# Hybrid attention and gated-recurrence layer with a Strassen-style feed-forward block

A Trainium2 kernel in Tile, and a series of changes to it. Each change is traced through the code, then its result is given.

The kernel takes 2048 tokens in two halves of 1024 and runs attention, a gated recurrence, the output projection and a gated feed-forward block, with float32 operands split into a rounded part and a remainder for TensorE. `gate_up` stores combinations of the activations into DRAM tiles held by `Act`, and `down` multiplies them with combined weights as the seven entries of `PRODUCTS`. Six of these are split a second time by `STEPS`, eight jobs each, which needs the sums `t1`, `t2`, `t3` and `t4` of the blocks t11, t21, t12 and t22. Results gather in the SBUF tiles `H` (tokens 512 to 1023 of a half) and `L` (tokens 0 to 511), are squared into a `Stats` accumulator, scaled by `finish` and sent to `out`. Dependencies tracked on tiles, the slot counts of each tag and some `issue_after` edges order the engines and DMAs.

## The inputs

The reference program's inputs, by name, type and shape:

~~~text
x: float32 [1, 2048, 1024]
norm_mix_w: float32 [1, 1024]
w_in: float32 [1, 1024, 2816]
b_attn: float32 [1, 768]
lb_logits: float32 [2, 512]
hg_norm_w: float32 [1, 128]
sinks: float32 [1, 8]
w_out: float32 [1, 1024, 1024]
norm_ffn_w: float32 [1, 1024]
w_gate: float32 [1, 1024, 2816]
w_up: float32 [1, 1024, 2816]
conv_w: float32 [1, 3, 2816]
conv_b: float32 [1, 2816]
w_down: float32 [1, 2816, 1024]
final_norm_w: float32 [1024]
~~~

## The kernel

This version passes the check below. Parts that the changes do not touch are left out, as marked.

~~~python
import math
from contextlib import ExitStack, contextmanager
import concourse.bass as bass
import concourse.tile as tile
from concourse import mybir
from concourse._compat import with_exitstack
F32 = mybir.dt.float32
F32R = mybir.dt.float32r
U32 = mybir.dt.uint32
I32 = mybir.dt.int32
AF = mybir.ActivationFunctionType
ALU = mybir.AluOpType
AX = mybir.AxisListType
PSUM = bass.MemoryType.PSUM
P = 128
D = 1024
KT = D // P
S = 2048
HALF = 1024
NH = S // HALF
TT = HALF // P
NB = HALF // 512
HG = 4
ATT_J = 4
HD = 64
FF = 2816
FT = FF // P
EPS = 1e-6
KG = 5
REST = FT // 2 - 2 * KG
QUADS = ["A11", "A12", "A21", "A22"]
PRODUCTS = [("P3", "S4", "B22", 1), ("P1", "A11", "B11", 1), ("P6", "S2", "T2", -1), ("P5", "S1", "T1", -1),
            ("P7", "S3", "T3", 1), ("P2", "A12", "B21", 1), ("P4", "A22", "T4", -1)]
TWICE = ("P3", "P1", "P6", "P5", "P7", "P2")
LATE = ("B21",)
STEPS = [("X", "t11", "w11", 1), ("Y", "t1", "s1", 1), ("X", "t2", "s2", -1), ("Y", "t22", "s4", 1),
         ("X", "t3", "s3", 1), ("Z", "t21", "w12", -1), ("V", None, None, 1), ("W", "t4", "w22", 1)]
BEHIND = {1: {0: 1}, 2: {0: "pu", 2: "po", 5: "pot"}}
LEVELS = [1, 2, 4, 8, 16, 32, 64]
NEG = -1.0e30
UT = 7
RAW = 3
GB = 3
WARM = 9
TAIL_WARM = 7
LV = 4
ORDER = """
H0 A0 H0 W0 V0 H0 G0 H0 A0 A0 H0 H0 H1 H0 H1 H1 H1 A0 A1 A0 G1 A1 A1 H1 H1 A1 A1 H2 H1 A2 H2 H2 H2 A2 H3 G2 A2 H2 A2 H2 A2 H2 A3 H3 H3 H3 A3 A3 H3 S A3 H3 A3 H3
"""
SPLIT = (0, 4, 1, 5, 2, 6)
@with_exitstack
def hymba_layer(ctx: ExitStack, tc: tile.TileContext, a: dict, out: bass.AP):
    nc = tc.nc
    def pool(name, bufs=1, space=None, stack=ctx, **kw):
        if space is not None:
            kw["space"] = space
        return stack.enter_context(tc.tile_pool(name=name, bufs=bufs, **kw))
    cp = pool("const")
    sp = pool("small", bufs=2)
    sp.tile([P, 48], F32, name="pad", bufs=1)
# ... lines 61 to 69 left out
    def ps(kind, name):
        return spaces[kind].tile([P, 512], F32, tag=kind, name=name)
    aux = ("hg", "at")
    def halves():
        return [(b, slice(b * 512, (b + 1) * 512)) for b in range(NB)]
    nmw = cp.tile([P, KT], F32, name="nmw")
    warm, eps = [t[:, i:i + 1] for t in [cp.tile([P, 2], F32, name="warm")] for i in range(2)]
    battn = cp.tile([P, 6], F32, name="battn")
    bq = cp.tile([P, ATT_J], F32, name="bq")
    hgw = cp.tile([P, 1], F32, name="hgw")
    lbm = cp.tile([P, HG], F32, name="lbm")
    nc.scalar.dma_start(nmw, a["norm_mix_w"])
    ones = cp.tile([P, P], F32, name="ones")
    nc.vector.memset(ones, 1.0)
    nc.gpsimd.memset(eps, EPS)
    ones_r = cp.tile([P, P], F32R, name="ones_r")
    nc.vector.memset(ones_r.bitcast(F32), 1.0)
    ident = cp.tile([P, P], F32, name="ident")
    nc.gpsimd.memset(ident, 1.0)
    nc.gpsimd.affine_select(out=ident, in_=ident, compare_op=ALU.is_equal, fill=0.0,
                            base=0, pattern=[[-1, P]], channel_multiplier=1)
    def without_use(bank, n, behind=None):
        with tc.issue_after(behind.ins) if behind else ExitStack():
            for _ in range(n):
                nc.tensor.matmul(bank[:, 0:P], ones, ones, start=True, stop=True)
    without_use(ps("at", "idle"), WARM)
    state = cp.tile([P, HG, P], F32, name="state")
    nc.vector.memset(state, 0.0)
    kc = cp.tile([P, 2, P], F32R, name="kcarry")
    vc = cp.tile([P, P], F32, name="vcarry")
    halo = cp.tile([P, FT, 2], F32, name="halo")
# ... lines 101 to 104 left out
    def constants():
        C.own = cp.tile([P, P], F32, name="own")
        C.ownT = cp.tile([P, P], F32, name="ownT")
        C.prevT = cp.tile([P, P], F32, name="prevT")
# ... lines 109 to 113 left out
        for m in LEVELS[:5]:
            t = cp.tile([P, 64], F32, tag="mask64", name="mask64", bufs=1)
# ... lines 116 to 121 left out
            C.lmask[m] = cp.tile([P, 16], F32, name=f"lmask{m}")
            nc.vector.tensor_reduce(C.lmask[m], t.rearrange("p (i t) -> p t i", i=4), axis=AX.X, op=ALU.add)
        C.ident = cp.tile([P, 32], F32, name="ident32")
# ... lines 125 to 129 left out
        C.sinkb = cp.tile([P, ATT_J, 2], F32, name="sinkb")
        nc.sync.dma_start(C.sinkb.rearrange("p j k -> p (j k)"), a["sinks"].to_broadcast([P, 8]))
        C.nfw = cp.tile([P, KT], F32, name="nfw")
        nc.sync.dma_start(C.nfw, a["norm_ffn_w"])
        C.fnw = cp.tile([P, KT], F32, name="fnw")
        nc.sync.dma_start(C.fnw, a["final_norm_w"])
        C.cw = cp.tile([P, FT, 4], F32, name="cw")
        nc.sync.dma_start(C.cw, a["conv"])
        lbl = cp.tile([P, 2, HG], F32, name="lbl")
        nc.sync.dma_start(lbl, a["lb_logits"])
        nc.vector.tensor_tensor(lbm, lbl[:, 0], lbl[:, 1], op=ALU.max)
        lbe = cp.tile([P, 2, HG], F32, name="lbe")
# ... lines 142 to 145 left out
        C.lb = cp.tile([P, HG], F32, name="lb")
        nc.vector.tensor_tensor(C.lb, lbe[:, 0], lbm, op=ALU.mult)
        C.omlb = cp.tile([P, HG], F32, name="omlb")
        nc.vector.tensor_scalar(C.omlb, C.lb, -1.0, 1.0, op0=ALU.mult, op1=ALU.add)
    def rsqrt(ss, n, scale, keep=None, table=False):
        ms = sp.tile([P, n], F32, tag=f"ms{n}", name="ms")
        nc.vector.tensor_scalar(ms, ss, -0.5 * scale, -0.5 * EPS, op0=ALU.mult, op1=ALU.add)
        y = sp.tile([P, n], F32, tag=f"y{n}{keep}", name="y")
# ... lines 154 to 159 left out
        t = sp.tile([P, n], F32, tag=f"t{n}", name="t")
# ... lines 161 to 165 left out
    def raw4(src):
        t = wp.tile([P, D], F32, tag="raw", name="raw", bufs=RAW)
        if src is not None:
            nc.sync.dma_start(t, src)
        return t
    def prep(src, slots=False):
        raw = raw4(src)
        hi, lo = [hp.tile([P, D], F32R, tag="m", name=f"w{t}", bufs=KT) if slots else
                  wp.tile([P, D], F32R, tag=t, name=f"w{t}", bufs=2) for t in ("hi", "lo")]
        nc.scalar.copy(hi, raw)
        nc.vector.tensor_tensor(lo, raw, hi.bitcast(F32), op=ALU.subtract)
        return hi, lo
# ... lines 178 to 195 left out
    def new_x():
        return (xp.tile([P, HALF], F32R, tag="xh", name="XH", bufs=KT),
                xp.tile([P, HALF], F32R, tag="xl", name="XL", bufs=KT))
    def split(src, w=None, eng=None, dst=None):
        h, l = dst or new_x()
        if w is None:
            nc.scalar.copy(h, src)
            (eng or nc.vector).tensor_tensor(l, src, h.bitcast(F32), op=ALU.subtract)
        else:
            nc.scalar.activation(h, src, AF.Identity, scale=w)
            nc.vector.scalar_tensor_tensor(l, src, w, h.bitcast(F32), op0=ALU.mult, op1=ALU.subtract)
        return h, l
    class Stats:
        def __init__(self, acc, sq=None, k=0):
            self.acc, self.sq, self.k, self.last = acc, sq, k, None
        def halves(self):
            n = self.acc.shape[-1] // 2
            return [Stats(self.acc[:, i * n:(i + 1) * n], self.sq, self.k) for i in range(2)]
        def square(self, src):
            t = self.acc if self.k == 0 else self.sq()[:, 0:src.shape[-1]] if self.sq else src
            r = nc.scalar.activation(t, src, AF.Square)
            self.k += 1
            if self.k > 1:
                self.last = nc.vector.tensor_tensor(self.acc, self.acc, t, op=ALU.add)
            return r
        def add(self, src, apart=False):
            if apart:
                t = self.sq()[:, 0:src.shape[-1]]
                nc.scalar.activation(t, src, AF.Square)
                return t
            self.square(src)
            return self.last
        def inverse(self, keep, last=None):
            n = self.acc.shape[-1]
            nt = n // P
# ... lines 231 to 245 left out
        def column(self):
            n = self.acc.shape[-1]
            rs = self.rs = sp.tile([P, n // P], F32, tag="rs", name="rs")
            row = dp.tile([1, n], F32, name="row")
            nc.sync.dma_start(row, self.acc[0:1])
            nc.sync.dma_start(rs, row.rearrange("o (c t) -> (o t) c", t=P))
        def everywhere(self, part, kinds, two=False):
            n = self.acc.shape[-1]
            for b in range(n // 512):
                a = self.acc[:, b * 512:(b + 1) * 512]
                s = ps(kinds[b % 2], "psum")
                if two:
                    hi, lo = part("hi", F32R), part("lo", F32R)
                    split_into(hi, lo, a)
                    nc.tensor.matmul(s, ones_r, hi, start=True, stop=False)
                    nc.tensor.matmul(s, ones_r, lo, start=False, stop=True)
                else:
                    marks["psum"] = nc.tensor.matmul(s, ones, a, start=True, stop=True)
                y, t = part("y"), part("t")
                nc.scalar.activation(y, s, AF.Abs_reciprocal_sqrt, scale=1.0 / D, bias=eps)
                nc.vector.tensor_scalar(a, s, -0.5 / D, -0.5 * EPS, op0=ALU.mult, op1=ALU.add)
                nc.scalar.activation(t, y, AF.Square)
                nc.vector.tensor_tensor(t, t, a, op=ALU.mult)
                nc.vector.scalar_tensor_tensor(a, t, 1.5, y, op0=ALU.add, op1=ALU.mult)
        def total(self, part, kind, last=None):
            a = self.acc
            n = a.shape[-1]
            s = ps(kind, "psum")[:, 0:n]
            y, t = part("y")[:, 0:n], part("t")[:, 0:n]
            more = last is not None
            marks["psum"] = nc.tensor.matmul(s, ones, a, start=True, stop=not more, skip_group_check=more)
            if more:
                nc.tensor.matmul(s, ones, last, start=False, stop=True, skip_group_check=True)
            nc.scalar.activation(y, s, AF.Abs_reciprocal_sqrt, scale=1.0 / D, bias=eps)
            nc.vector.tensor_scalar(a, s, -0.5 / D, -0.5 * EPS, op0=ALU.mult, op1=ALU.add)
            nc.scalar.activation(t, y, AF.Square)
            nc.vector.tensor_tensor(t, t, a, op=ALU.mult)
            nc.vector.scalar_tensor_tensor(a, t, 1.5, y, op0=ALU.add, op1=ALU.mult)
        def spread(self, bank=None):
            n = self.acc.shape[-1]
            w = min(n, 512)
            for b in range(n // w):
                pb = ps(aux[b % 2 if bank is None else bank], "pinv")[:, 0:w]
                marks["pinv"] = nc.tensor.matmul(pb, ones, self.acc[:, b * w:(b + 1) * w], start=True, stop=True)
                if bank is not None:
                    return pb
                nc.scalar.copy(self.acc[:, b * w:(b + 1) * w], pb)
    def inv_tile():
        return xp.tile([P, HALF], F32, tag="inv", name="invb", bufs=1)
    def slot(name):
        return hp.tile([P, HALF], F32, tag="m", name=name, bufs=KT)
    def load(hf, X, stage):
        st = Stats(inv_tile())
        for kt in range(KT):
            x = stage()
            X.append(new_x())
            nc.sync.dma_start(x, a["xT"][kt, :, hf * HALF:(hf + 1) * HALF])
            split(x, nmw[:, kt:kt + 1], dst=X[kt])
            st.add(x)
            yield st
    def cut(h, l, src, c):
        r = nc.scalar.copy(h[:, c], src[:, c])
        nc.vector.tensor_tensor(l[:, c], src[:, c], h[:, c].bitcast(F32), op=ALU.subtract)
        return r
    def head(X):
        st = Stats(inv_tile())
        raw = [raw4(None) for _ in range(3)]
        W = [tuple(wp.tile([P, D], F32R, tag=t, name=f"w{t}", bufs=2) for t in ("hi", "lo")) for _ in range(2)]
# ... lines 314 to 316 left out
        def part_of(i, c, queue=nc.sync):
            queue.dma_start(raw[i][:, c], a["w_att"][ATT_J + i][:, c])
# ... lines 319 to 331 left out
        def turn(f, *args):
            with tc.issue_after(on_act[-1].ins) if on_act else ExitStack():
                on_act.append(f(*args))
        def tile_of_x(kt):
            X.append(new_x())
            for c in [h for _, h in halves()] if kt == 0 else [slice(0, HALF)]:
                turn(split_w, xt[kt][:, c], nmw[:, kt:kt + 1], [t[:, c] for t in X[kt]])
                if kt == 0 and c.start == 0:
                    turn(cut, *W[0], raw[0], k0)
        def split_w(src, w, dst):
            h, l = dst
            r = nc.scalar.activation(h, src, AF.Identity, scale=w)
            nc.vector.scalar_tensor_tensor(l, src, w, h.bitcast(F32), op0=ALU.mult, op1=ALU.subtract)
            return r
# ... lines 346 to 371 left out
        F = tuple(hp.tile([P, D], F32R, tag="m", name=f"w{t}", bufs=KT) for t in ("hi", "lo"))
# ... lines 373 to 384 left out
    def first_unit(X, i, then={}, kind="mm"):
        return unit(a["w_att"][ATT_J + i], X, "kv", kind=kind, then=then)
    def rows(kv):
        return slice(kv * HD, (kv + 1) * HD)
    def att_keys(hf, kv, invb, p):
        KS = p.tile([P, 2, P + HALF], F32R, name="KS")
        V = p.tile([P, 1 + TT, P], F32, name="V")
# ... lines 392 to 394 left out
        kT, vT = [p.tile([P, HALF], F32, tag="t4", name=n, bufs=2) for n in ("kT", "vT")]
# ... lines 396 to 414 left out
    def attend(hf, j, X, invb, KS, V, mix, p):
# ... lines 416 to 422 left out
        for g in range(NB):
            sc = p.tile([P, 2, 4, P], F32, tag="sc", name="sc", bufs=2)
            gs = slice(g * 512, (g + 1) * 512)
            for kv in range(2):
                r, other = rows(kv), rows(1 - kv)
                qh, ql = [p.tile([P, 512], F32R, tag="pp", name=n, bufs=4) for n in ("qh", "ql")]
# ... lines 429 to 452 left out
            m = p.tile([P, 2, 4], F32, tag="mx", name="m", bufs=2)
# ... lines 454 to 457 left out
            es = p.tile([P, 2, 4], F32, tag="es", name="es", bufs=2)
            nc.vector.tensor_tensor(es, sk, m, op=ALU.subtract)
            nc.vector.tensor_scalar(m, m, -1.0, None, op0=ALU.mult)
            den = p.tile([P, 2, 4], F32, tag="den", name="den", bufs=2)
# ... lines 462 to 471 left out
        for g, sc in enumerate(scs):
            pm = []
            for kv in range(2):
                pm.append([p.tile([P, 4, P], F32, tag="pp", name=n, bufs=4) for n in ("po", "pp")])
# ... lines 476 to 504 left out
    def hgrn(hf, h, X, invb, vs, WG, mix, p, fu=None):
        fu = fu or unit(a["w_f"][h], X, "f")
        f = p.tile([P, HALF], F32, tag="f", name="f", bufs=1)
# ... lines 508 to 516 left out
        QK = p.tile([P, 2, HALF], F32, tag="QK", name="QK", bufs=1)
        Q, K = QK[:, 0], QK[:, 1]
        nc.vector.tensor_scalar(K, f, -1.0, 1.0, op0=ALU.mult, op1=ALU.add)
        nc.vector.tensor_tensor(Q, q, f, op=ALU.mult)
        ST = p.tile([P, TT, P], F32, tag="t4", name="ST", bufs=2)
# ... lines 522 to 526 left out
        strip = p.tile([P, TT, 32], F32, tag="strip", name="strip")
        def products(x, y, n):
            d = p.tile([P, HALF], F32, tag="G", name="dd", bufs=GB)[:, 0:TT * 4 * n]
            nc.vector.tensor_tensor(d, x, y, op=ALU.mult)
            return d.rearrange("p (c i n) -> p c i n", i=4, n=n)
# ... lines 532 to 543 left out
        def gate():
            gu = unit(WG.get(h, a["w_g"][h]), X, "g")
            for b, bs in halves():
                nc.vector.tensor_tensor(q[:, bs], gu[b], invb[:, bs], op=ALU.mult)
                nc.scalar.activation(gu[b], q[:, bs], AF.Sigmoid)
                nc.vector.tensor_tensor(q[:, bs], q[:, bs], gu[b], op=ALU.mult)
# ... lines 550 to 553 left out
        R = TT // 2
        def place(m, pl):
            plv = pl[:, 0:R * 32].rearrange("p (r b c m) -> p r b c m", r=R, c=2, m=m)
            moved, odd = [p.tile([P, R, 16], F32, tag="lv", name=n, bufs=LV) for n in ("moved", "odd")]
# ... lines 558 to 577 left out
        for m in LEVELS:
# ... lines 579 to 585 left out
            if m > 1:
                G = p.tile([P, 2, HALF // 2], F32, tag="G", name="G", bufs=GB)
# ... lines 588 to 610 left out
            if m < 64:
                nc.vector.tensor_tensor(Fv[:, :, 0], Fv[:, :, 0], Fv[:, :, 1], op=ALU.mult)
                F = Fv[:, :, 0]
            else:
                F = sp.tile([P, nb], F32, tag="F", name="F")
# ... lines 616 to 632 left out
        Kn = p.tile([P, TT, P], F32, tag="t4", name="Kn", bufs=2)
# ... lines 634 to 639 left out
        if h == 0:
            p.tile([P, 16], F32, name="pad", bufs=1)
        SS = p.tile([P, TT, P], F32, tag="SS", name="SS", bufs=1)
# ... lines 643 to 657 left out
        on = p.tile([P, TT, P], F32, tag="t4", name="on", bufs=2)
        ss = p.tile([P, TT], F32, tag="ss", name="ss", bufs=2)
# ... lines 660 to 688 left out
    def project_v(hf, parts, X, rs, p):
        v = p.tile([P, HG, TT, P], F32, name="v")
# ... lines 691 to 703 left out
    def split_into(h, l, src, eng=None):
        return (nc.scalar.copy(h, src),
                (eng or nc.vector).tensor_tensor(l, src, h.bitcast(F32), op=ALU.subtract))
    @contextmanager
    def behind(*instructions):
        with ExitStack() as st:
            for i in instructions:
                st.enter_context(tc.issue_after(i.ins))
            yield
    class Operands:
        def __init__(self, p):
            self.p, self.t = p, {}
        def get(self, op, i):
            if (op, i // 2) not in self.t:
                if op in ("B11", "T1", "B21"):
                    pl, tags, n = self.p, ("xh2", "xl2"), 6
                else:
                    pl, tags, n = xp, ("xh", "xl"), KT
                self.t[op, i // 2] = [pl.tile([P, 2, 512], F32R, tag=t, name=op, bufs=n) for t in tags]
            h, l = self.t[op, i // 2]
            return h[:, i % 2], l[:, i % 2]
    def out_proj(hf, M, p, kept, qp):
# ... lines 726 to 729 left out
        sts = [Stats(acc[:, bs], lambda: p.tile([P, 512], F32, tag="ut", name="sq", bufs=UT)) for _, bs in halves()]
        ops = Operands(qp)
        v = {}
        W = [prep(a["w_out"][d], d > 1) for d in range(4)]
# ... lines 734 to 736 left out
        for d, part in parts:
# ... lines 738 to 741 left out
            if d == KT - 2:
                W += [prep(a["w_out"][k]) for k in (d, d + 1)]
                first = prep_pair(a["w_gate"][0], a["w_gate"][1],
                                  lambda n: p.tile([P, D], F32R, tag="ga", name=n, bufs=2),
                                  lambda n: p.tile([P, 512], F32, tag="ut", name=n, bufs=UT))
# ... lines 747 to 754 left out
            w = [t[:, bs] if d < KT - 1 else p.tile([P, 512], F32, tag="ut", name="v7", bufs=UT) for _, bs in halves()]
# ... lines 756 to 769 left out
            if d < 4:
                split_into(*ops.get("B11", d), t[:, lo])
                t1 = p.tile([P, 512], F32, tag="ut", name="t1", bufs=UT)
# ... lines 773 to 797 left out
    def prep_pair(src1, src2, home=None, ut=None):
        r1, r2 = raw4(src1), raw4(src2)
        lo, hi = slice(0, 512), slice(512, D)
        def ring():
            return (wp.tile([P, D], F32R, tag="hi", name="whi", bufs=2),
                    wp.tile([P, D], F32R, tag="lo", name="wlo", bufs=2))
        def m(name, shape=[P, D], dt=F32R):
            return hp.tile(shape, dt, tag="m", name=name, bufs=KT)
        A = None if home else ring()
# ... lines 807 to 810 left out
        else:
            S = m("S", [P, D], F32)
            S1, S2, S4 = S[:, lo], S[:, hi], r1[:, hi]
        B = Sh, Sl = [(home or m)(n) for n in ("Sh", "Sl")]
# ... lines 815 to 823 left out
        if not A:
            A = ring()
            split_into(*A, r1)
        R = ring()
        dd = m("S4", [P, 2, 512])
        def rest():
            split_into(*R, r2)
            split_into(dd[:, 0], dd[:, 1], S4)
# ... lines 832 to 836 left out
    def pair_unit(W, ops, p, evac, then={}, sooner=False, behind_first=None):
        before = []
        def prod(o, w, t, more=False):
            with behind(*before) if behind_first else ExitStack():
                before[:] = [product(o, w, t, more)]
            return before[0]
# ... lines 843 to 852 left out
        def out(o, name):
            t = p.tile([P, 512], F32, tag="ut", name=name, bufs=UT)
            copied[:] = [nc.scalar.copy(t, o)]
            return t
        copied = []
        X = ps("mm", "X")
# ... lines 859 to 862 left out
        Z = ps("at", "Z")
        prod(Z, "A12", "B21")
        evac(0, 0, Z, s1)
        if behind_first:
            Y = ps("hg", "Y")
# ... lines 868 to 876 left out
            X = ps("mm", "X")
# ... lines 878 to 880 left out
        if sooner:
            Y = ps("hg", "Y")
# ... lines 883 to 886 left out
        if not sooner:
            Y = ps("hg", "Y")
# ... lines 889 to 898 left out
    def gate_up(hf, ops, hs, nxt, last, p, acts, quads, arrive, leave, settle):
        lo, hi = slice(0, 512), slice(512, HALF)
        invb = hs.acc
        def ring(name, dt=F32):
            return p.tile([P, 512], dt, tag="ut", name=name, bufs=UT)
        srcs = [w[2 * pr:2 * pr + 2] for pr in range(FT // 2) for w in (a["w_gate"], a["w_up"])]
        for pr in range(FT // 2):
            f0 = 2 * pr
            W, nxt = nxt, None
            ga = [p.tile([P, HALF + 64], F32, tag="ga", name="ga", bufs=2)[:, 0:2 + HALF] for _ in range(2)]
# ... lines 909 to 917 left out
            def flush():
                while later:
                    later.pop(0)()
# ... lines 921 to 923 left out
                def behind_first(copied):
                    nonlocal nxt
                    with behind(*last(copied)):
                        nxt = prep_pair(srcs[1][0], srcs[1][1])
# ... lines 928 to 948 left out
            def up(i, j, x, y):
                dst = ys[i][:, j * 512:(j + 1) * 512]
                if y is not None:
                    nc.vector.tensor_tensor(y, x, y, op=ALU.add)
                    x = y
                nc.vector.tensor_tensor(dst, x, dst, op=ALU.mult)
            W = nxt
# ... lines 956 to 962 left out
            y1, y2 = ys
            if pr == FT // 2 - 1 and hf + 1 < NH:
                ahead = first_units(hf + 1, ring)
            def store(op, t):
                return acts[op].store(hf, pr, t)
            tt = slot("T13")
            store("B11", y1[:, lo])
            store("B21", y2[:, lo])
            store("B22", y2[:, hi])
            nc.vector.tensor_tensor(tt[:, lo], y1[:, hi], y1[:, lo], op=ALU.subtract)
            store("T1", tt[:, lo])
            nc.vector.tensor_tensor(tt[:, hi], y2[:, hi], y1[:, hi], op=ALU.subtract)
            copied = store("T3", tt[:, hi])
            nc.vector.tensor_tensor(y1[:, lo], tt[:, hi], y1[:, lo], op=ALU.add)
            store("T2", y1[:, lo])
            nc.vector.tensor_tensor(y2[:, lo], y2[:, lo], y1[:, lo], op=ALU.subtract)
            store("T4", y2[:, lo])
            if pr % 2 == 1:
                for op in acts:
                    acts[op].combine(hf, pr // 2)
            if hf == 0:
                for _ in range(3 if pr else 0):
                    next(quads, None)
            if pr < 2 * KG:
                with tc.issue_after(copied.ins):
                    for _ in range(2 if hf or pr > 3 else 0):
                        next(weight_sums, None)
        return ahead if hf + 1 < NH else None
    def first_units(hf, ring):
        X = []
        W = prep(a["w_att"][ATT_J])
# ... lines 994 to 999 left out
        return X, kv, xs.acc, xs.rs, f0
    def plus(dst, src, **kw):
        return nc.gpsimd.dma_start(dst, src, accum_op=ALU.add, **kw)
    class Act:
        def __init__(self, op, twice):
            self.op, self.twice = op, twice
            names = ("t11", "t1", "t21", "t4", "t3", "t22", "t2") if twice else ("t11", "t21", "t12", "t22")
            self.t = {n: dp.tile([P, KG, 512], F32, name=f"{op}{n}") for n in names}
            self.rest = [dp.tile([P, REST, 512], F32, name=f"{op}rest{hf}") for hf in range(NH)]
        def store(self, hf, pr, src):
            if pr >= 2 * KG:
                nc.sync.dma_start(self.rest[hf][:, pr - 2 * KG], src)
                return
            k, g = divmod(pr, 2)
            first, copy = f"t{g + 1}{hf + 1}", None
            if self.twice:
                first, copy = {(0, 0): ("t11", "t1"), (0, 1): ("t21", "t4"), (1, 0): ("t3", None),
                               (1, 1): ("t22", "t2")}[hf, g]
            t = self.t
            nc.sync.dma_start(t[first][:, k], src)
            if self.op in LATE:
                if copy:
                    nc.sync.dma_start(t[copy][:, k], src)
                return
            if copy:
                return nc.gpsimd.dma_start(t[copy][:, k], t[first][:, k])
            if self.twice:
                return plus(t["t1"][:, k], t["t3"][:, k])
        def combine(self, hf, k):
            if self.twice and hf and self.op not in LATE:
                t = self.t
                plus(t["t3"][:, k], t["t22"][:, k])
                plus(t["t2"][:, k], t["t1"][:, k])
                plus(t["t4"][:, k], t["t2"][:, k])
    wparts, wtwice = {}, {}
    def down_quads():
        N = wparts
        for q in ("A21", "A22", "A11", "A12"):
            for m in range(2):
                t = N[q, m] = dp.tile([P, FT // 2, 256], F32, name=f"{q}{m}")
# ... lines 1040 to 1050 left out
    def down_sums():
        N = wparts
        def copy(name, x):
            for m in range(2):
                t = N[name, m] = dp.tile([P, FT // 2, 256], F32, name=f"{name}{m}")
                nc.gpsimd.dma_start(t, N[x, m])
                yield
        def more(name, y):
            for m in range(2):
                for c in (slice(0, 8), slice(8, 11)):
                    plus(N[name, m][:, c], N[y, m][:, c])
                yield
        g0, g1 = slice(0, KG), slice(KG, 2 * KG)
        def copies(w):
            t = wtwice[w] = {"w11": N[w, 0][:, g0], "w12": N[w, 0][:, g1], "w21": N[w, 1][:, g0],
                             "w22": N[w, 1][:, g1]}
            for name, x in (("s1", "w21"), ("s3", "w11"), ("s2", "w11"), ("s4", "w12")):
                t[name] = dp.tile([P, KG, 256], F32, name=f"{w}{name}")
                nc.gpsimd.dma_start(t[name], t[x])
                yield
        def totals(w):
            t = wtwice[w]
            for name, y in (("s1", "w22"), ("s3", "w21"), ("s2", "s1"), ("s4", "s2")):
                plus(t[name], t[y], max_dma_last_dim=KG * 1024)
                yield
        for name, x, y in (("S1", "A22", "A21"), ("S3", "A11", "A21"), ("S2", "A11", "S1")):
# ... lines 1077 to 1087 left out
    def down(kept, acts, ends):
        pools = {}
        homes = {"first": (("ah0", [P, KG, 512], 2), ("al0", [P, KG, 512], 2),
                           ("wh0", [P, KG, 256], 2), ("wl0", [P, KG, 256], 2)),
                 "second": (("ah1", [P, KG, 512], 2), ("al1", [P, KG, 512], 2), ("wh1", [P, KG, 256], 2),
                            ("wl1", [P, KG, 256], 2), ("L", [P, 2, 512], 4), ("u", [P, 512], 4),
                            ("rah", [P, REST, 512], 2), ("ral", [P, REST, 512], 2),
                            ("rwh", [P, 2, REST * 256], 1), ("rwl", [P, 2, REST * 256], 1)),
                 "third": (("hi", [P, 2, 512], 8), ("R", [P, 2, 512], 4), ("acc", [P, 512], 4))}
        shapes = {tag: (home, shape, n) for home, tags in homes.items() for tag, shape, n in tags}
        def tile_of(tag, name, dt=F32):
            home, shape, n = shapes[tag]
            return pools[home].tile(shape, dt, tag=tag, name=name, bufs=n)
        def ring(name, dt=F32):
            return tile_of("u", name, dt)
        def add(t, o):
            return nc.vector.tensor_tensor(t, t, o, op=ALU.add)
        def quarter(hf, i, b, m, tag):
            t = tile_of(tag, "h")
            nc.sync.dma_start(t, kept[hf, i, b, m])
            return t
        def part(h, l, sign, raw):
            if sign > 0:
                nc.scalar.copy(h, raw)
                return nc.vector.tensor_tensor(l, raw, h.bitcast(F32), op=ALU.subtract)
            else:
                nc.scalar.activation(h, raw, AF.Identity, scale=-1.0)
                return nc.vector.scalar_tensor_tensor(l, raw, -1.0, h.bitcast(F32), op0=ALU.mult, op1=ALU.subtract)
        count = {"a": 0, "w": 0}
        class Operand:
            def __init__(self, src, sign, tags, pieces=(slice(0, None),)):
                self.src, self.sign, self.tags, self.l, self.h = src, sign, tags, None, None
                self.pieces, self.cuts, self.staged = pieces, 0, {}
            def stage(self, n):
                for i, ks in enumerate(self.pieces[:n]):
                    src = self.src[:, ks]
                    size = src.shape[1] * src.shape[2]
                    t = self.staged[i] = raw4(None)[:, 0:size].rearrange("p (k m) -> p k m", k=src.shape[1])
                    nc.sync.dma_start(t, src)
            def place(self):
                kind = self.tags[0][0]
                if kind in count:
                    n, count[kind] = count[kind], count[kind] + 1
                    self.tags = [t + "01"[n % 4 > 1] for t in self.tags]
            def fetch(self):
                if self.l is None:
# ... lines 1134 to 1138 left out
                    else:
                        for ks in self.pieces[len(self.staged):]:
                            self.loaded = nc.sync.dma_start(self.l[:, ks].bitcast(F32), self.src[:, ks])
            def cut(self, n=None):
                self.fetch()
                if self.h is None:
                    self.h = tile_of(self.tags[0], self.tags[0], F32R)
                if isinstance(self.src, list):
                    for i, sign in enumerate(self.sign if self.cuts == 0 else ()):
                        self.split = part(self.h[:, i], self.l[:, i], sign, self.l[:, i].bitcast(F32))
                    self.cuts = 1
                else:
                    for ks in self.pieces[self.cuts:n]:
                        raw = self.staged.get(self.cuts, self.l[:, ks].bitcast(F32))
                        self.split = part(self.h[:, ks], self.l[:, ks], self.sign, raw)
                        self.cuts += 1
        PARTS = (slice(0, 2), slice(2, 4), slice(4, KG))
        WPARTS = (slice(0, 4), slice(4, KG))
        ALL = (slice(0, None),)
        A, W, RA, RW = ("ah", "al"), ("wh", "wl"), ("rah", "ral"), ("rwh", "rwl")
        def matmuls(o, w, wc, x, n, f, l, cols=slice(0, 512), first=0):
            for k in range(first, n):
                c = slice(k * 256 + wc, k * 256 + wc + P)
                wh, wl = [t[:, c] for t in w]
                xh, xl = x.h[:, k, cols], x.l[:, k, cols]
                nc.tensor.matmul(o, wh, xh, start=f and k == 0, stop=False, skip_group_check=True)
                nc.tensor.matmul(o, wh, xl, start=False, stop=False, skip_group_check=True)
                r = nc.tensor.matmul(o, wl, xh, start=False, stop=l and k + 1 == n, skip_group_check=True)
            return r
        def whole(w):
            return [t.rearrange("p k m -> p (k m)") for t in (w.h, w.l)]
        H, L, U = {}, {}, {}
        SUMS = {("P6", 3): ("t1", "t3"), ("P5", 3): ("t3", "t22"), ("P5", 7): ("t2", "t1"), ("P7", 3): ("t4", "t2")}
        HIGH = {("P7", 1): [(0, 0, 0)], ("P7", 2): [(0, 0, 1)], ("P7", 4): [(1, 0, 0)], ("P2", 0): [(1, 0, 1)],
                ("P2", 1): [(0, 1, 0)], ("P2", 2): [(0, 1, 1)], ("P2", 4): [(1, 1, 0)], ("P2", 5): [(1, 1, 1)]}
        jobs = []
        def rests(w, op, sign):
            return ([Operand(acts[op].rest[hf], 1, RA) for hf in range(NH)],
                    Operand([wparts[w, m][:, 2 * KG:].rearrange("p k m -> p (k m)") for m in range(2)],
                            (sign, -sign), RW))
        def rest(o, m, e, hf, ra, rw, f, l, cols=slice(0, 512)):
            return matmuls(o, [t[:, m] for t in (rw.h, rw.l)], e * P, ra[hf], REST, f, l, cols)
        def twofold(name, w, op, sign):
            ra, rw = rests(w, op, sign)
            banks, keep = {}, {}
            def total(m, hf, r):
                if name == "P1":
                    U[m, hf] = r
                    plus(kept[hf, 0, 0, m], r)
                elif name == "P3":
                    add(H[hf, 0, m], r)
                elif name == "P5":
                    add(H[hf, 0, m], r)
                    add(H[hf, 1, m], r)
                elif name == "P2":
                    L[hf, 0, m] = r
                else:
                    add(U[m, hf], r)
                    add(H[hf, 0 if name == "P6" else 1, m], U[m, hf])
                    if name == "P7":
                        plus(kept[hf, 1, 0, m], U[m, hf])
            for n, (bank, xn, wn, sg) in enumerate(STEPS):
                x = xn and Operand(acts[op].t[xn], 1, A, ALL if jobs else PARTS)
                y = wn and Operand(wtwice[w][wn], sign * sg, W, ALL if jobs else WPARTS)
                first = bank in "XYZW" and bank not in [b for b, _, _, _ in STEPS[:n]]
                out = {3: ("u2", 0, 1), 5: ("s1", 0, 0), 6: ("s5", 1, 1), 7: ("u3", 1, 0)}.get(n)
                copy = {0: "s1", 1: "s5", 2: "u2", 4: "u3"}.get(n)
                def run(n=n, bank=bank, x=x, y=y, first=first, out=out, copy=copy):
                    if first:
                        kinds = aux if bank == "Y" else ("mm", "mm")
                        banks[bank] = [ps(k, bank) for k in kinds]
                    if copy and name == "P2":
                        keep[copy] = L[copy]
                    elif copy:
                        keep[copy] = tile_of("L" if name in ("P3", "P1") else "R", copy)
                    for e, o in enumerate(banks["X" if bank == "V" else bank]):
                        if x:
                            matmuls(o, whole(y), e * P, x, KG, first, not out)
                        if out:
                            key, m, hf = out
                            rest(o, m, e, hf, ra, rw, False, True)
                            nc.vector.tensor_tensor(keep[key][:, e], o, keep[key][:, e], op=ALU.add)
                        elif name == "P2":
                            nc.vector.tensor_tensor(keep[copy][:, e], o, keep[copy][:, e], op=ALU.add)
                        else:
                            nc.scalar.copy(keep[copy][:, e], o)
                    if out:
                        key, m, hf = out
                        total(m, hf, keep[key])
                        if (name, n) in SUMS:
                            spent = nc.gpsimd.memset(keep[key][:, 0, 0:32], 0.0)
                            with tc.issue_after(spent.ins):
                                for op in LATE:
                                    t = acts[op].t
                                    plus(*[t[i] for i in SUMS[name, n]], max_dma_last_dim=KG * 1024)
                    for args in HIGH.get((name, n), ()):
                        done_high(*args)
                    if (name, n) == ("P2", 6):
                        high[0].everywhere(ring, aux, True)
                jobs.append(([t for t in (x, y) if t] + ([*ra, rw] if n == 3 else []), run))
        def stats():
            return Stats(tile_of("acc", "acc"), lambda: ring("sq"))
        def done(st, t, d, apart=False):
            r = st.add(t, apart)
            nc.scalar.activation(t, t, AF.Identity, scale=C.fnw[:, d:d + 1])
            return r
        def done_high(hf, i, m):
            if hf not in high:
                high[hf] = stats()
            for e in range(2):
                done(high[hf], H[hf, i, m][:, e], 4 * i + 2 * m + e)
        def done_low(hf, m):
            if hf not in low:
                low[hf] = stats()
            for e in range(2):
                done(low[hf], L[hf, 0, m][:, e], 2 * m + e)
        def finish(T, st, hf, b, queues, cols=slice(0, 512), some=range(KT)):
            c0 = hf * HALF + b * 512
            for d in some:
                t = T[hf, d // 4, d % 4 // 2][:, d % 2, cols]
                nc.vector.tensor_tensor(t, t, st.acc, op=ALU.mult)
                queues[d % len(queues)].dma_start(out[d, :, c0 + cols.start:c0 + cols.stop], t)
        high, low = {}, {}
        for name, w, op, sign in PRODUCTS:
            if name in TWICE:
                twofold(name, w, op, sign)
        name, w, op, sign = PRODUCTS[-1]
        ra, rw = rests(w, op, sign)
        Ws = {(m, g): Operand(wparts[w, m][:, g * KG:(g + 1) * KG], sign * (1 - 2 * m), W)
              for m in range(2) for g in range(2)}
        xs = {(hf, g): Operand(acts[op].t[f"t{g + 1}{hf + 1}"], 1 if g == hf else -1, A)
              for hf in range(NH) for g in range(2)}
        def column(hf, d, cols, st, apart=False):
            m, e = divmod(d, 2)
            o = ps("mm", "pd")[:, cols]
            for g in range(2):
                matmuls(o, whole(Ws[m, g]), e * P, xs[hf, g], KG, g == 0, False, cols)
            rest(o, m, e, hf, ra, rw, False, True, cols)
            t = L[hf, 1, m][:, e, cols]
            added = add(t, o)
            return added, done(st, t, d + 4, apart)
        full, c0, c1 = slice(0, 512), slice(0, 256), slice(256, 512)
        def end_column(hf, d):
            if hf not in low:
                low[hf] = stats()
            column(hf, d, full, low[hf])
            if (hf, d) == (0, 0):
                high[1].everywhere(ring, aux, True)
                with tc.issue_after(Ws[0, 1].split.ins):
                    finish(H, high[0], 0, 1, [nc.sync])
                done_low(0, 0)
                done_low(0, 1)
            if (hf, d) == (0, 1):
                with tc.issue_after(rw.split.ins):
                    finish(H, high[1], 1, 1, [nc.sync])
                done_low(1, 0)
                done_low(1, 1)
            if (hf, d) == (0, 3):
                low[0].everywhere(ring, aux, True)
            if (hf, d) == (1, 0):
                finish(L, low[0], 0, 0, [nc.sync])
        def to_end():
            early, late = low[1].halves()
            for d in (2, 3):
                column(1, d, c0, early)
            early.total(ring, "hg")
            column(1, 2, c1, late)
            finish(L, early, 1, 0, [nc.sync], c0, range(4))
            added, sq = column(1, 3, c1, late, True)
            with tc.issue_after(added.ins):
                finish(L, early, 1, 0, [nc.sync], c0, range(4, KT))
            late.total(ring, "at", sq)
            finish(L, late, 1, 0, [nc.scalar, nc.sync], c1)
        jobs[-1][0].extend([xs[0, 0], Ws[0, 0]])
        jobs.append(([xs[0, 1], Ws[0, 1], *ra, rw], lambda: end_column(0, 0)))
        jobs.append(([Ws[1, 0], Ws[1, 1]], lambda: end_column(0, 1)))
        jobs.append(([], lambda: end_column(0, 2)))
        jobs.append(([xs[1, 0]], lambda: end_column(0, 3)))
# ... lines 1317 to 1319 left out
        def prepare(n):
            for t in jobs[n + 3][0] if n + 3 < len(jobs) else ():
                t.fetch()
            for t in jobs[n + 2][0] if n + 2 < len(jobs) else ():
                t.cut()
# ... lines 1325 to 1337 left out
        pools["first"].tile([P, 56], F32, name="pad", bufs=1)
# ... lines 1339 to 1341 left out
        LOW = {fifth - 1: [("s1", 0, 0, 0)], fifth: [("s5", 1, 0, 1)], fifth + 1: [("u2", 1, 0, 0)],
               fifth + 2: [("u3", 0, 0, 1)], fifth + 4: [(None, 0, 1, 0), (None, 0, 1, 1)],
               fifth + 5: [(None, 1, 1, 0), (None, 1, 1, 1)]}
        for n in range(-2, len(jobs)):
            prepare(n)
            for key, hf, i, m in LOW.get(n, ()):
                with tc.issue_after(jobs[n + 3][0][0].loaded.ins):
                    t = quarter(hf, i, 0, m, "L" if key else "R")
                L[key or (hf, i, m)] = t
            if n in (0, len(STEPS) * 2):
                with tc.issue_after(jobs[n + 3][0][0].loaded.ins):
                    for hf in range(NH):
                        for m in range(2):
                            H[hf, n > 0, m] = quarter(hf, n > 0, 1, m, "hi")
            if n >= 0:
                with tc.issue_after(ends[0].ins) if n == 0 else ExitStack():
                    jobs[n][1]()
    X = []
    *nxt, summed = X, *head(X)
    kept = {(hf, i, b, m): dp.tile([P, 2, 512], F32, name=f"keep{hf}{i}{b}{m}")
            for hf in range(NH) for i in range(2) for b in range(NB) for m in range(2)}
    acts = {op: Act(op, n in TWICE) for n, _, op, _ in PRODUCTS}
    quads, weight_sums = down_quads(), down_sums()
    ends = []
    product = down(kept, acts, ends)
    for hf in range(NH):
        X, kv, invb, rs, f0 = nxt
        with ExitStack() as st:
            p = pool(f"mix{hf}", stack=st, reuse_waits="tile")
            KS, V = att_keys(hf, kv, invb, p)
            mix = [None] * KT
            vs = []
            M, WG = {}, {}
# ... lines 1375 to 1395 left out
        with ExitStack() as st:
# ... lines 1397 to 1399 left out
            def arrive():
                if hf + 1 == NH:
                    next(product)
            def leave():
                qp.tile([P, 56], F32, name="pad", bufs=1)
                early.close()
                if hf + 1 == NH:
                    next(product)
            def settle(marks):
                if hf + 1 == NH:
                    with tc.issue_after(marks[0].ins):
                        next(product)
                    ends.append(marks[1])
# ... lines 1413 to 1418 left out
    def cols(w, idx):
        t = w[:, idx].reshape(KT, P, len(idx))
        return t.transpose(1, 0, 2).reshape(P, -1)
# ... lines 1422 to 1456 left out
def kernel(**inputs):
# ... lines 1458 to 1462 left out
    aps = {k[3:]: nc.dram_tensor(k, v.shape, mybir.dt.from_np(v.dtype), kind="ExternalInput").ap()
           for k, v in arrays.items()}
    out = nc.dram_tensor("out", (KT, P, S), F32, kind="ExternalOutput").ap()
# ... lines 1466 to 1470 left out
~~~

## The check

Each version is built for the chip and then run in the instruction-level simulator with its race detector on. The run must end, and the outputs must be finite and agree with the reference within bounds. A version can fail by a data race (a PSUM bank conflict among them), a semaphore race, a deadlock, NaN or inf, wrong values, a read of memory that it has not written, or a refusal by the build. The simulator fills memory that was never written with NaN and refuses most reads of bytes that still belong to an earlier tile. Tile gives a tile its slot at its first write; tiles of one tag take their slots in the order in which the code first writes them, while other ready work may be reordered; a deadlock over slots is found when the kernel is built.

## Change 1, to the kernel above

~~~diff
--- before.py
+++ after.py
@@ -1026,7 +1026,7 @@
             if self.twice:
                 return plus(t["t1"][:, k], t["t3"][:, k])
         def combine(self, hf, k):
-            if self.twice and hf and self.op not in LATE:
+            if self.twice and hf:
                 t = self.t
                 plus(t["t3"][:, k], t["t22"][:, k])
                 plus(t["t2"][:, k], t["t1"][:, k])
@@ -1109,10 +1109,10 @@
         def part(h, l, sign, raw):
             if sign > 0:
                 nc.scalar.copy(h, raw)
-                return nc.vector.tensor_tensor(l, raw, h.bitcast(F32), op=ALU.subtract)
+                nc.vector.tensor_tensor(l, raw, h.bitcast(F32), op=ALU.subtract)
             else:
                 nc.scalar.activation(h, raw, AF.Identity, scale=-1.0)
-                return nc.vector.scalar_tensor_tensor(l, raw, -1.0, h.bitcast(F32), op0=ALU.mult, op1=ALU.subtract)
+                nc.vector.scalar_tensor_tensor(l, raw, -1.0, h.bitcast(F32), op0=ALU.mult, op1=ALU.subtract)
         count = {"a": 0, "w": 0}
         class Operand:
             def __init__(self, src, sign, tags, pieces=(slice(0, None),)):
@@ -1145,12 +1145,12 @@
                     self.h = tile_of(self.tags[0], self.tags[0], F32R)
                 if isinstance(self.src, list):
                     for i, sign in enumerate(self.sign if self.cuts == 0 else ()):
-                        self.split = part(self.h[:, i], self.l[:, i], sign, self.l[:, i].bitcast(F32))
+                        part(self.h[:, i], self.l[:, i], sign, self.l[:, i].bitcast(F32))
                     self.cuts = 1
                 else:
                     for ks in self.pieces[self.cuts:n]:
                         raw = self.staged.get(self.cuts, self.l[:, ks].bitcast(F32))
-                        self.split = part(self.h[:, ks], self.l[:, ks], self.sign, raw)
+                        part(self.h[:, ks], self.l[:, ks], self.sign, raw)
                         self.cuts += 1
         PARTS = (slice(0, 2), slice(2, 4), slice(4, KG))
         WPARTS = (slice(0, 4), slice(4, KG))
@@ -1284,13 +1284,11 @@
             column(hf, d, full, low[hf])
             if (hf, d) == (0, 0):
                 high[1].everywhere(ring, aux, True)
-                with tc.issue_after(Ws[0, 1].split.ins):
-                    finish(H, high[0], 0, 1, [nc.sync])
+                finish(H, high[0], 0, 1, [nc.sync])
                 done_low(0, 0)
                 done_low(0, 1)
             if (hf, d) == (0, 1):
-                with tc.issue_after(rw.split.ins):
-                    finish(H, high[1], 1, 1, [nc.sync])
+                finish(H, high[1], 1, 1, [nc.sync])
                 done_low(1, 0)
                 done_low(1, 1)
             if (hf, d) == (0, 3):
~~~

The change makes `combine` cover `B21` too, keeps the `SUMS` additions in `run`, drops `split` and its return from `part`, and removes the `issue_after` around two `finish` calls. Two things are to be checked: whether `t1`, `t2`, `t3` and `t4` of `acts["B21"]` receive each addend exactly once, and whether `finish` scales the `H` tiles only after `everywhere` has completed `st.acc`.

`store` still returns early for `B21`, so `t1` starts as t11, `t2` as t22, `t4` as t21, and `t3` as the half-1 block t12. `combine` now makes `t3` = t12+t22, `t2` = t22+t11 and `t4` = t21+t22+t11, with t12 still missing from `t1`. The `SUMS` additions in P6, P5 and P7 then give `t1` = t11+t12+t22, `t3` = t12+2·t22 and `t2` = 2·t11+t12+2·t22; `t4` becomes 3·t11+t12+t21+3·t22.

In `P2`, `u2` (hf 1, m 0) is t11·w11 − t2·s2 + t1·s1 + t22·s4 plus the rest term. `totals` makes `s2` = w11+s1 and `s4` = w12+s2, so t11 should cancel and t22 should carry w12. Instead −s2·t11 remains and t22 carries w12 − w11. `total` stores this as `L[1, 0, 0]`, feature blocks 0 and 1 of hf 1.

Each `finish` multiply reads `st.acc`, which `everywhere` wrote earlier in the code, so the tracked dependency orders it without the edge. The doubled addends alone corrupt the output.

Verdict: it gives wrong values.

Result: the version gave wrong values.

~~~text
output 0 (1, 2048, 1024): relative error 3.185e-01 (under 2e-2 is asked for); farthest at (0, 1451, 198): 63.44182205200195 for -24.03319549560547
~~~

## Change 2, to the kernel above

~~~diff
--- before.py
+++ after.py
@@ -1284,13 +1284,11 @@
             column(hf, d, full, low[hf])
             if (hf, d) == (0, 0):
                 high[1].everywhere(ring, aux, True)
-                with tc.issue_after(Ws[0, 1].split.ins):
-                    finish(H, high[0], 0, 1, [nc.sync])
+                finish(H, high[0], 0, 1, [nc.sync])
                 done_low(0, 0)
                 done_low(0, 1)
             if (hf, d) == (0, 1):
-                with tc.issue_after(rw.split.ins):
-                    finish(H, high[1], 1, 1, [nc.sync])
+                finish(H, high[1], 1, 1, [nc.sync])
                 done_low(1, 0)
                 done_low(1, 1)
             if (hf, d) == (0, 3):
~~~

The change lets the two `finish` calls on `H` in `end_column` be scheduled without an edge behind the splits of `Ws[0, 1]` and `rw`. Two things are to be checked: whether tile dependencies alone make each `finish` multiply follow the last writes of its `H` tile and of `st.acc`, and whether the slots that `done_low` and later operands need can still be granted without deadlock.

`done` writes each `H` half last with `nc.scalar.activation(t, t, AF.Identity, ...)`. For `high[0]` the last such call is at `("P2", 2)` and `everywhere` is at `("P2", 6)`; for `high[1]` they are at `("P2", 5)` and in `end_column(0, 0)`. `finish` for hf 0 is traced after both in `end_column(0, 0)`, and for hf 1 in `end_column(0, 1)`. Its multiply reads `t` and `st.acc`, so read-after-write dependencies on those two tiles hold it behind the scaling and behind the final `scalar_tensor_tensor` into `a`. The removed edges pointed at splits of `Ws[0, 1]` and `rw`, whose data `finish` never touches.

`finish` allocates nothing: it multiplies in place and sends `t` to `out`. Tag `hi` has 8 slots for the 8 tiles `H[hf, i, m]`, and tag `acc` has 4 for `high[0]`, `high[1]`, `low[0]` and `low[1]`, so neither is reused. The squares of `done_low` use tag `u`, but for the first into `low[1]`, which is written to its `acc` tile; weights use their own tags; no slot of `u` or of the weights' tags is held by a `finish`. No later writer waits on a `finish` for its slot, so no circle over slots can form.

Verdict: it passes the check.

Result: the version passed the check.

## Change 3, on top of change 2

~~~diff
--- before.py
+++ after.py
@@ -32,7 +32,6 @@
 PRODUCTS = [("P3", "S4", "B22", 1), ("P1", "A11", "B11", 1), ("P6", "S2", "T2", -1), ("P5", "S1", "T1", -1),
             ("P7", "S3", "T3", 1), ("P2", "A12", "B21", 1), ("P4", "A22", "T4", -1)]
 TWICE = ("P3", "P1", "P6", "P5", "P7", "P2")
-LATE = ("B21",)
 STEPS = [("X", "t11", "w11", 1), ("Y", "t1", "s1", 1), ("X", "t2", "s2", -1), ("Y", "t22", "s4", 1),
          ("X", "t3", "s3", 1), ("Z", "t21", "w12", -1), ("V", None, None, 1), ("W", "t4", "w22", 1)]
 BEHIND = {1: {0: 1}, 2: {0: "pu", 2: "po", 5: "pot"}}
@@ -1017,16 +1016,12 @@
                                (1, 1): ("t22", "t2")}[hf, g]
             t = self.t
             nc.sync.dma_start(t[first][:, k], src)
-            if self.op in LATE:
-                if copy:
-                    nc.sync.dma_start(t[copy][:, k], src)
-                return
             if copy:
                 return nc.gpsimd.dma_start(t[copy][:, k], t[first][:, k])
             if self.twice:
                 return plus(t["t1"][:, k], t["t3"][:, k])
         def combine(self, hf, k):
-            if self.twice and hf and self.op not in LATE:
+            if self.twice and hf:
                 t = self.t
                 plus(t["t3"][:, k], t["t22"][:, k])
                 plus(t["t2"][:, k], t["t1"][:, k])
@@ -1109,10 +1104,10 @@
         def part(h, l, sign, raw):
             if sign > 0:
                 nc.scalar.copy(h, raw)
-                return nc.vector.tensor_tensor(l, raw, h.bitcast(F32), op=ALU.subtract)
+                nc.vector.tensor_tensor(l, raw, h.bitcast(F32), op=ALU.subtract)
             else:
                 nc.scalar.activation(h, raw, AF.Identity, scale=-1.0)
-                return nc.vector.scalar_tensor_tensor(l, raw, -1.0, h.bitcast(F32), op0=ALU.mult, op1=ALU.subtract)
+                nc.vector.scalar_tensor_tensor(l, raw, -1.0, h.bitcast(F32), op0=ALU.mult, op1=ALU.subtract)
         count = {"a": 0, "w": 0}
         class Operand:
             def __init__(self, src, sign, tags, pieces=(slice(0, None),)):
@@ -1145,12 +1140,12 @@
                     self.h = tile_of(self.tags[0], self.tags[0], F32R)
                 if isinstance(self.src, list):
                     for i, sign in enumerate(self.sign if self.cuts == 0 else ()):
-                        self.split = part(self.h[:, i], self.l[:, i], sign, self.l[:, i].bitcast(F32))
+                        part(self.h[:, i], self.l[:, i], sign, self.l[:, i].bitcast(F32))
                     self.cuts = 1
                 else:
                     for ks in self.pieces[self.cuts:n]:
                         raw = self.staged.get(self.cuts, self.l[:, ks].bitcast(F32))
-                        self.split = part(self.h[:, ks], self.l[:, ks], self.sign, raw)
+                        part(self.h[:, ks], self.l[:, ks], self.sign, raw)
                         self.cuts += 1
         PARTS = (slice(0, 2), slice(2, 4), slice(4, KG))
         WPARTS = (slice(0, 4), slice(4, KG))
@@ -1168,7 +1163,6 @@
         def whole(w):
             return [t.rearrange("p k m -> p (k m)") for t in (w.h, w.l)]
         H, L, U = {}, {}, {}
-        SUMS = {("P6", 3): ("t1", "t3"), ("P5", 3): ("t3", "t22"), ("P5", 7): ("t2", "t1"), ("P7", 3): ("t4", "t2")}
         HIGH = {("P7", 1): [(0, 0, 0)], ("P7", 2): [(0, 0, 1)], ("P7", 4): [(1, 0, 0)], ("P2", 0): [(1, 0, 1)],
                 ("P2", 1): [(0, 1, 0)], ("P2", 2): [(0, 1, 1)], ("P2", 4): [(1, 1, 0)], ("P2", 5): [(1, 1, 1)]}
         jobs = []
@@ -1225,12 +1219,6 @@
                     if out:
                         key, m, hf = out
                         total(m, hf, keep[key])
-                        if (name, n) in SUMS:
-                            spent = nc.gpsimd.memset(keep[key][:, 0, 0:32], 0.0)
-                            with tc.issue_after(spent.ins):
-                                for op in LATE:
-                                    t = acts[op].t
-                                    plus(*[t[i] for i in SUMS[name, n]], max_dma_last_dim=KG * 1024)
                     for args in HIGH.get((name, n), ()):
                         done_high(*args)
                     if (name, n) == ("P2", 6):
~~~

The change removes `LATE` and `SUMS`, so `store` and `combine` treat `B21` like the other `TWICE` operands, and drops `split` and its return from `part`. Two things are to be checked: whether `t1`, `t2`, `t3` and `t4` of `acts["B21"]` receive each addend once and in the right order, and whether no remaining code reads `split`, `LATE` or `SUMS`.

At hf 0, `store` now fills `t11` and `t21` from `src` and copies them to `t1` and `t4` on the gpsimd queue. At hf 1 the even `pr` fills `t3` with block t12, and `plus(t["t1"][:, k], t["t3"][:, k])` makes `t1` = t11+t12. The odd `pr` fills `t22`, copies it to `t2`, and `combine(1, pr // 2)` follows: `t3` = t12+t22, `t2` = t22+t11+t12, `t4` = t21+t22+t11+t12. Each `k` from 0 to 4 passes once, and `t3` grows only after `t1` has read it.

The Trainium skill's page "DMA: Bandwidth & Descriptors" requires an accumulating DMA to wait for the semaphore of an earlier DMA on the same bytes. The dependencies tracked on these DRAM tiles supply such waits, also for the later fetches by `P2`.

`LATE` was read in `store`, `combine` and `run`, and `SUMS` in `run`; the diff deletes all those lines. The reads of `.split` were arguments of two `issue_after` calls, which the version it starts from no longer has in `end_column`. `part` still issues both writes, to `h` and `l`, so its missing return value changes no data.

Verdict: it passes the check.

Result: the version passed the check.

## Change 4, on top of change 3

~~~diff
--- before.py
+++ after.py
@@ -32,6 +32,7 @@
 PRODUCTS = [("P3", "S4", "B22", 1), ("P1", "A11", "B11", 1), ("P6", "S2", "T2", -1), ("P5", "S1", "T1", -1),
             ("P7", "S3", "T3", 1), ("P2", "A12", "B21", 1), ("P4", "A22", "T4", -1)]
 TWICE = ("P3", "P1", "P6", "P5", "P7", "P2")
+LATE = ("B21",)
 STEPS = [("X", "t11", "w11", 1), ("Y", "t1", "s1", 1), ("X", "t2", "s2", -1), ("Y", "t22", "s4", 1),
          ("X", "t3", "s3", 1), ("Z", "t21", "w12", -1), ("V", None, None, 1), ("W", "t4", "w22", 1)]
 BEHIND = {1: {0: 1}, 2: {0: "pu", 2: "po", 5: "pot"}}
@@ -1021,7 +1022,7 @@
             if self.twice:
                 return plus(t["t1"][:, k], t["t3"][:, k])
         def combine(self, hf, k):
-            if self.twice and hf:
+            if self.twice and hf and self.op not in LATE:
                 t = self.t
                 plus(t["t3"][:, k], t["t22"][:, k])
                 plus(t["t2"][:, k], t["t1"][:, k])
@@ -1163,6 +1164,7 @@
         def whole(w):
             return [t.rearrange("p k m -> p (k m)") for t in (w.h, w.l)]
         H, L, U = {}, {}, {}
+        SUMS = {("P6", 3): ("t1", "t3"), ("P5", 3): ("t3", "t22"), ("P5", 7): ("t2", "t1"), ("P7", 3): ("t4", "t2")}
         HIGH = {("P7", 1): [(0, 0, 0)], ("P7", 2): [(0, 0, 1)], ("P7", 4): [(1, 0, 0)], ("P2", 0): [(1, 0, 1)],
                 ("P2", 1): [(0, 1, 0)], ("P2", 2): [(0, 1, 1)], ("P2", 4): [(1, 1, 0)], ("P2", 5): [(1, 1, 1)]}
         jobs = []
@@ -1219,6 +1221,12 @@
                     if out:
                         key, m, hf = out
                         total(m, hf, keep[key])
+                        if (name, n) in SUMS:
+                            spent = nc.gpsimd.memset(keep[key][:, 0, 0:32], 0.0)
+                            with tc.issue_after(spent.ins):
+                                for op in LATE:
+                                    t = acts[op].t
+                                    plus(*[t[i] for i in SUMS[name, n]], max_dma_last_dim=KG * 1024)
                     for args in HIGH.get((name, n), ()):
                         done_high(*args)
                     if (name, n) == ("P2", 6):
~~~

The change restores `LATE`, its exclusion in `combine` and the `SUMS` additions in `run`, while `store` keeps treating `B21` like the other operands. Two things are to be checked: whether `store` and `SUMS` together add each term to `t1`, `t2`, `t3` and `t4` of `acts["B21"]` exactly once, and whether the `memset` on `keep[key]` lands only after `total` has finished reading that tile.

`store` has no `LATE` branch in the version it starts from, so for `B21` at hf 1 and even `pr` it runs `plus(t["t1"][:, k], t["t3"][:, k])`. With t12 as the block in `t3`, `t1` is already t11+t12 for every `k`. `combine` skips `B21`, and `SUMS` has four additions: `("P6", 3)` adds `t3` to `t1` a second time, giving t11+2·t12. `("P5", 3)` makes `t3` = t12+t22, which is right. `("P5", 7)` makes `t2` = t22+t11+2·t12, and `("P7", 3)` makes `t4` = t21+t22+t11+2·t12.

`P2` builds `u3` (hf 0, m 1) from t11·w11 − t2·s2 + t3·s3 + t4·w22. The weight on t12 should be −s2+s3+w22 = 0, with `s2` = w11+w21+w22 and `s3` = w11+w21. Here it is −2·s2+s3+2·w22 = −s3, so half-1 data leaks into `L[0, 0, 1]`, feature blocks 2 and 3 of hf 0.

The memset is traced after `total`, whose vector adds read the same tile, so a write-after-read dependency orders it. That place holds; the doubled t12 makes the output wrong.

Verdict: it gives wrong values.

Result: the version gave wrong values.

~~~text
output 0 (1, 2048, 1024): relative error 1.928e-01 (under 2e-2 is asked for); farthest at (0, 299, 376): -41.050758361816406 for 26.23037338256836
~~~
